# A change to a kernel

A Trainium2 kernel in raw Bass. Each change is traced through the code before it is run; then its result is given, and at the end why.

## The inputs

From the reference program:

~~~python
D_MODEL = 1024
BATCH = 1
SEQ = 1024
DEPTH = 2
N_EVEN = (DEPTH + 1) // 2
N_ODD = DEPTH // 2
LRU_WIDTH = 512
LRU_BLOCKS = 8
LRU_BLOCK = LRU_WIDTH // LRU_BLOCKS
LRU_CONV = 4
LRU_C = 8.0
MLA_HEADS = 8
Q_LORA = 256
KV_LORA = 128
QK_NOPE = 64
QK_ROPE = 32
V_HEAD = 64
ROPE_THETA = 10000.0
Q_BLOCK = 128
EVEN_IN = 2 * LRU_WIDTH + Q_LORA + KV_LORA + QK_ROPE
EVEN_MIX = LRU_WIDTH + MLA_HEADS * V_HEAD
M_HEADS = 4
M_QK = 128
M_V = 256
M_CHUNK = 64
GATE_CAP = 15.0
ODD_IN = 2 * M_HEADS * M_QK + 2 * M_HEADS * M_V + 2 * M_HEADS
ODD_MIX = M_HEADS * M_V
D_FF = 2816
FFN_CONV = 3
EPS = 1e-6
kernel_name = "hybrid_rglru_mla_mlstm_convffn"
~~~

The reference program's inputs, by name, type and shape:

~~~text
x: float32 [1, 1024, 1024]
positions: int32 [1, 1024]
e_norm_g: float32 [1, 1024]
e_w_in: float32 [1, 1024, 1440]
e_lru_conv_w: float32 [1, 4, 512]
e_lru_conv_b: float32 [1, 512]
e_lru_w_a: float32 [1, 8, 64, 64]
e_lru_b_a: float32 [1, 8, 64]
e_lru_w_x: float32 [1, 8, 64, 64]
e_lru_b_x: float32 [1, 8, 64]
e_lru_lambda: float32 [1, 512]
e_q_norm_g: float32 [1, 256]
e_w_qb: float32 [1, 256, 768]
e_kv_norm_g: float32 [1, 128]
e_w_kvb: float32 [1, 128, 1024]
e_w_out: float32 [1, 1024, 1024]
o_norm_g: float32 [1, 1024]
o_w_in: float32 [1, 1024, 3080]
o_b_igate: float32 [1, 4]
o_b_fgate: float32 [1, 4]
o_out_norm_g: float32 [1, 1024]
o_w_out: float32 [1, 1024, 1024]
f_norm_g: float32 [2, 1024]
f_w_up: float32 [2, 1024, 5632]
f_conv_w: float32 [2, 3, 5632]
f_conv_b: float32 [2, 5632]
f_w_down: float32 [2, 2816, 1024]
final_norm_g: float32 [1024]
~~~

## The kernel

This version passes the check below. Parts that the changes do not touch are left out, as marked.

~~~python
from contextlib import ExitStack
import numpy as np
import concourse.bass as bass
from concourse import mybir
ALU = mybir.AluOpType
ACT = mybir.ActivationFunctionType
F32 = mybir.dt.float32
F32R = mybir.dt.float32r
I32 = mybir.dt.int32
AX_X = mybir.AxisListType.X
P = 128
D = 1024
S = 1024
HALF = 512
KT = D // P
TT = S // P
EPS = 1e-6
LRU_W = 512
LRU_T = LRU_W // P
# ... lines 20 to 22 left out
NOPE, ROPE, VH = 64, 32, 64
QK = NOPE + ROPE
# ... lines 25 to 27 left out
GATE_CAP = 15.0
D_FF = 2816
FT = D_FF // P
FG = FT // 2
RING = 4
STAGE = 2
T_L0_OUT = 2 * LRU_T + 4
T_FFN0 = T_L0_OUT + KT
T_L1 = T_FFN0 + 3 * FT
T_L1_V = T_L1 + 2 * MH
T_L1_O = T_L1_V + 8
T_L1_OUT = T_L1_O + KT
T_FFN1 = T_L1_OUT + KT
# ... lines 41 to 48 left out
NPAR = _n
C_ID, C_ONE, C_TRI, C_MASKQ, C_MASKS, C_ROPE = 0, P, 2 * P, 3 * P, 4 * P, 5 * P
# ... lines 51 to 60 left out
        self.eng, self.sem, self.n, self.shift = eng, sem, 0, 0
    def link(self, ins):
        ins.then_inc(self.sem, 1)
        self.n += 1
        self.eng.wait_ge(self.sem, self.shift + self.n)
    def add(self, ins):
        ins.then_inc(self.sem, 1)
        self.n += 1
        return self.n
# ... lines 70 to 77 left out
def build(nc, wt, xt, pos, par, con, wqb, wkvb, wlru, wg, spill, out, upto=4):
    with ExitStack() as ctx:
# ... lines 80 to 82 left out
        def sem(name):
            if name not in sems:
                sems[name] = ctx.enter_context(nc.semaphore(name))
            return sems[name]
# ... lines 87 to 89 left out
        KB = 1024
# ... lines 91 to 97 left out
        ahi = at("ahi", 40 * KB, [P, KT, S], F32R)
        alo = at("alo", 72 * KB, [P, KT, S], F32R)
# ... lines 100 to 102 left out
        pars = at("pars", c0, [P, NPAR])
# ... lines 104 to 108 left out
        sq = at("sq", nw, [P, 2, S])
        xnf = at("xnf", nw + 8 * KB, [P, 2, S])
        acc = at("acc", nw + 16 * KB, [P, S])
        diag = at("diag", nw + 16 * KB, [P, S])
        sqb = at("sqb", sh, [P, 2, S])
        diagb = at("diagb", sh + 8 * KB, [P, S])
        hT = at("hT", sh, [P, KT, S])
# ... lines 116 to 132 left out
        lat = at("lat", x0, [P, 3, S])
# ... lines 134 to 141 left out
        hid_hi = at("hid_hi", sh + 32 * KB, [P, 2, S], F32R)
        hid_lo = at("hid_lo", sh + 40 * KB, [P, 2, S], F32R)
        upg = at("upg", sh + 48 * KB, [P, S + 2])
        upv = at("upv", sh + 52 * KB + 32, [P, S + 2])
        cvg = at("cvg", sh + 56 * KB + 64, [P, S])
        cvv = at("cvv", sh + 60 * KB + 64, [P, S])
# ... lines 148 to 178 left out
        ident = cons[:, C_ID:C_ID + P]
        ones = cons[:, C_ONE:C_ONE + P]
# ... lines 181 to 183 left out
        std, rstd = small[:, 0:8], small[:, 8:16]
        eps = small[:, 16:17]
# ... lines 186 to 189 left out
        one_col = ones[:, 0:1]
# ... lines 191 to 195 left out
            return [(a, min(4, qt + 1 - a)) for a in range(0, qt + 1, 4)]
# ... lines 197 to 202 stand in the diff
        half_done = sem("half_done")
        block = ctx.enter_context(nc.Block())
        @block.sync
        def _(sp):
            sp.dma_start(cons[:], con).then_inc(sem("const_in"), 16)
            sp.dma_start(pars[:], par).then_inc(sem("const_in"), 16)
            def load(t, n, round_):
                if n is not None:
                    sp.wait_ge(w_ready, n)
                sp.dma_start(stage[:, round_, :], wt[bass.ds(t * P, P), :]).then_inc(w_landed[round_], 16)
            for t in range(STAGE):
                load(t, None, t)
# ... lines 215 to 224 stand in the diff
                slot, st = r % RING, r % STAGE
                pool.wait_ge(w_landed[st], landed)
                if used is not None:
# ... lines 228 to 231 left out
                nc.gpsimd.tensor_tensor(wlo[:, slot, :], stage[:, st, :], whi[:, slot, :].bitcast(F32),
                                        ALU.subtract).then_inc(w_ready, 1)
# ... lines 234 to 236 left out
            with pool.Fori(1, TILES // RING) as i:
                for r in range(RING):
                    split(r, (i * (RING // STAGE) + r // STAGE + 1) * 16, i * RING + r + 1,
# ... lines 240 to 335 stand in the diff
            return ps[:, bank:bank + 2, :].rearrange("p a b -> p (a b)")
        def product3(bank, wcols, slot, rhs_k, k_first, k_last, tok):
            hi, lo = whi[:, slot, wcols], wlo[:, slot, wcols]
# ... lines 339 to 341 left out
        def m_tile(pe, t, slot, banks, evac=None, xn=None):
            pe.wait_ge(w_ready, t + 1)
            for s in range(2):
                if evac is not None:
                    evac(s)
                for k in range(KT):
                    if xn is not None:
                        xn(k, s)
                    mm = product3(ps[:, banks[s], :], slice(k * P, (k + 1) * P), slot,
# ... lines 351 to 378 stand in the diff
                                          (hid_hi[:, j, :], hid_lo[:, j, :]), j == 0, j == 1,
                                          slice(s * HALF, (s + 1) * HALF))
                            if n == 2 * KT - 1:
# ... lines 382 to 387 stand in the diff
                if not last:
# ... lines 389 to 400 stand in the diff
                n -= max(0, min(t, b) - a)
            for f in (T_FFN0, T_FFN1):
# ... lines 403 to 405 left out
        def act_mlp(act, ch, L, t0):
            hb = half_base(t0)
            def evac(n, t, gv, first=False):
                buf = upg if gv == 0 else upv
                if not first:
                    act.wait_ge(sem(L + "conv"), n * 2 + gv - 1)
                for s in range(2):
# ... lines 413 to 416 left out
                    nc.scalar.copy(buf[:, 2 + s * HALF:2 + (s + 1) * HALF],
                                   ps[:, 2 * gv + s, :]).then_inc(sem(L + "up_read"), 1)
            def finish(n, j, down=None):
                act.wait_ge(sem(L + "conv"), n * 2 + 2)
                nc.scalar.activation(cvg[:, :], cvg[:, :], ACT.Silu).then_inc(sem(L + "silu"), 1)
                act.wait_ge(sem(L + "prod"), n + 1)
                if down is not None:
                    act.wait_ge(w_used, down)
                nc.scalar.copy(hid_hi[:, j, :], cvv[:, :]).then_inc(sem(L + "hid_hi"), 1)
# ... lines 426 to 432 stand in the diff
                    finish(g * 2 + 2, 0, down=t + 6)
            for gv in range(2):
                evac(0, t0, gv, first=True)
# ... lines 436 to 439 left out
        def dve_mlp(dve, ch, L, t0, layer, next_norm):
            col = _cols[f"conv{layer}"]
            def conv_step(n, gv, i):
                def w(i):
                    return pars[:, bass.ds(n * 8 + (col + gv * 4 + i), 1)]
                src, dst = (upg, cvg) if gv == 0 else (upv, cvv)
                if i == 0:
                    dve.wait_ge(sem(L + "up_read"), n * 4 + 2 * gv + 2)
# ... lines 448 to 453 left out
                                                   op0=ALU.mult, op1=ALU.add).then_inc(sem(L + "conv"), 1)
            def conv(n, gv):
                for i in range(3):
                    conv_step(n, gv, i)
            def prod(n):
                dve.wait_ge(sem(L + "silu"), n + 1)
                nc.vector.tensor_tensor(cvv[:, :], cvg[:, :], cvv[:, :], ALU.mult).then_inc(sem(L + "prod"), 1)
            def lo(n, j):
                dve.wait_ge(sem(L + "hid_hi"), n + 1)
# ... lines 463 to 472 stand in the diff
                            dve.wait_ge(w_used, t_last + 1)
                        h = hT[:, m, s * HALF:(s + 1) * HALF]
                        nc.vector.tensor_tensor(h, h, ps[:, 4 + n % 4, :], ALU.add).then_inc(sem(L + "added"), 1)
# ... lines 476 to 487 stand in the diff
                    between = {n + 1: lambda n=n: conv_step(g * 2 + 2, 1, n) for n in range(3)}
                    between[7] = lambda: prod(g * 2 + 2)
                add(g, t + (3 if last else 5), last, between)
                if not last:
                    lo(g * 2 + 2, 0)
            dve.sem_inc(sem(L + "added"), 4)
# ... lines 494 to 504 left out
        def m_tiles(pe, t0, count, read, ready):
            with pe.Fori(0, count // 4) as i:
                for b in range(4):
# ... lines 508 to 514 stand in the diff
                for s in range(2):
                    if s == 0:
                        dve.wait_ge(half_done, hb + m + 1)
                    else:
# ... lines 519 to 533 stand in the diff
                    t = i * 4 + 2 * jj
                    m_tile(pe, t, 2 * jj, (0, 1), lambda s: pe.wait_ge(sem("xr_read"), j * 2 + 1),
                           lambda k, s: pe.wait_ge(sem("norm_ready"), s * KT + k + 1))
# ... lines 537 to 547 left out
            pe.wait_ge(sem("xr_read"), 2 * LRU_T + 1)
# ... lines 549 to 560 stand in the diff
            for c in range(TT):
# ... lines 562 to 565 left out
            def project(h, par, part):
# ... lines 567 to 571 left out
                if part < 2:
                    for k in range(2):
                        mm = nc.tensor.matmul(ps[:, 0, :], wh[:, par, k * P:(k + 1) * P], lat[:, k, tok],
# ... lines 575 to 648 left out
            head_pair(HEADS // 2 - 1, last=True)
# ... lines 650 to 658 stand in the diff
                    for k in range(KT):
                        wk, tok = slice(k * P, (k + 1) * P), slice(s * HALF, (s + 1) * HALF)
                        nc.tensor.matmul(ps[:, 4 + s, :], wghi[:, wk], ahi[:, k, tok], start=(k == 0), stop=False)
                        nc.tensor.matmul(ps[:, 4 + s, :], wghi[:, wk], alo[:, k, tok], start=False, stop=False)
                        mm = nc.tensor.matmul(ps[:, 4 + s, :], wglo[:, wk], ahi[:, k, tok], start=False,
                                              stop=(k == KT - 1))
                    mm.then_inc(sem("g_mm"), 1)
            def gates_turn():
                pe.wait_ge(sem("g_in"), 1)
                for c in range(TT):
                    mm = nc.tensor.transpose(ps[:, 6, c * 8:(c + 1) * 8], grow[:, c * P:(c + 1) * P], ident[0:8, 0:8])
# ... lines 670 to 689 left out
            def gates_stabilisers():
                pe.wait_ge(sem("g_MT"), 1)
# ... lines 692 to 698 stand in the diff
                    t = T_L1 + 2 * h + qk
                    m_tile(pe, t, t % RING, (2 * qk, 2 * qk + 1),
# ... lines 701 to 766 left out
            def chunk_turn(c):
                for b in range(2):
# ... lines 769 to 772 left out
                    for i in range(4):
                        h, e = 2 * b + i // 2, i % 2
                        mm = nc.tensor.transpose(ps[:, 7, i * P:(i + 1) * P], mhn[:, h, e * P:(e + 1) * P], ident)
# ... lines 776 to 785 left out
            chunk_turn(TT - 1)
# ... lines 787 to 795 stand in the diff
            for name in ("xr_read", "gelu", "lru_r", "lru_i", "probs"):
# ... lines 797 to 810 stand in the diff
            def lru_par(j, n):
                return pars[:, bass.ds(j * 8 + (_cols["lru"] + n), 1)]
# ... lines 813 to 815 left out
            nc.scalar.activation(tab[64:128, :], lat[64:128, 1, :], ACT.Sin,
                                 scale=cons[64:128, C_ROPE + 3:C_ROPE + 4]).then_inc(sem("tab_ready"), 1)
            with act.Fori(0, LRU_T // 2) as i:
                for jj in range(2):
# ... lines 820 to 839 left out
                    nc.scalar.activation(lc[:, :], lr[:, :], ACT.Exp,
                                         scale=small[:, bass.ds(j + 80, 1)]).then_inc(sem("lru_a"), 1)
                    act.wait_ge(sem("lru_a"), j + 1)
                    nc.scalar.activation(lr[:, :], lr[:, :], ACT.Tanh,
                                         scale=small[:, bass.ds(j + 20, 1)]).then_inc(sem("lru_u"), 1)
                    act.wait_ge(sem("lru_u"), j + 1)
                    nc.scalar.activation(ls[:, :], lr[:, :], ACT.Sqrt).then_inc(sem("lru_sq"), 1)
# ... lines 847 to 850 left out
            def latent(n, t, banks):
                act.wait_ge(w_used, t + 1)
# ... lines 853 to 864 stand in the diff
                nc.scalar.copy(ahi[:, j, :], ylru[:, j, :]).then_inc(sem("lru_hi"), 1)
            for c in range(TT):
                act.wait_ge(sem("v_mm"), c + 1)
                nc.scalar.copy(vtok[:, c, :], ps[:, 2 + c % 2, :]).then_inc(sem("v_read"), 1)
# ... lines 869 to 924 left out
            head_pair(HEADS // 2 - 1, last=True)
# ... lines 926 to 941 stand in the diff
            hb = half_base(T_L1)
            def head_part(h, qk):
                for s in range(2):
                    if s == 0:
                        act.wait_ge(half_done, hb + 2 * h + qk + 1)
                    else:
                        act.wait_ge(w_used, T_L1 + 2 * h + qk + 1)
# ... lines 949 to 1023 left out
            act.wait_ge(w_used, T_L1_OUT)
            for m in range(KT):
                act.wait_ge(sem("y_gated"), 2 * m + 2)
                nc.scalar.copy(ahi[:, m, :].rearrange("p (c t) -> p c t", c=TT),
                               vaug[:, :, m // 2, (m % 2) * P:(m % 2 + 1) * P]).then_inc(sem("L1hi"), 1)
# ... lines 1029 to 1041 stand in the diff
            for name in ("ylru", "xc_ready", "y_read", "o_read"):
                dve.sem_inc(sem(name), 1)
            nc.vector.memset(eps, EPS).then_inc(sem("eps_set"), 1)
            dve.sem_inc(sem("L0res"), 4)
# ... lines 1046 to 1055 left out
            ch.link(nc.vector.tensor_scalar(ang, posf, rc(0), None, ALU.mult))
# ... lines 1057 to 1063 stand in the diff
                elif k == 4:
# ... lines 1065 to 1071 stand in the diff
            ch.link(nc.vector.tensor_tensor(l1, l1, l2, ALU.mult))
# ... lines 1073 to 1084 left out
            with dve.Fori(0, LRU_T // 2) as i:
                ch.enter(i, 2 * 7)
                for jj in range(2):
# ... lines 1088 to 1106 left out
                    ch.link(nc.vector.tensor_tensor_scan(y, lc[:, :], ls[:, :], 0.0, ALU.mult, ALU.add))
                    dve.wait_ge(sem("gelu"), j + 1 + 1)
# ... lines 1109 to 1115 stand in the diff
            dve.wait_ge(w_used, T_L0_OUT)
            dve.wait_ge(sem("tab_ready"), 1)
            a32, b32 = slice(NOPE, QK), slice(QK, P)
            kr = spread_banks(6)
# ... lines 1120 to 1126 stand in the diff
                                               ).then_inc(sem("q_normed"), 1)
            for j in range(LRU_T):
                dve.wait_ge(sem("lru_hi"), j + 1)
                nc.vector.tensor_tensor(alo[:, j, :], ylru[:, j, :], ahi[:, j, :].bitcast(F32),
                                        ALU.subtract).then_inc(sem("lru_split"), 1)
# ... lines 1132 to 1186 left out
            with dve.Fori(0, HEADS // 2 - 1) as p:
                ch.enter(p, 36)
# ... lines 1189 to 1200 stand in the diff
            nc.vector.tensor_tensor(gz, ps[:, 6, 0:8 * TT], pcol("gate_b", 0, 8 * TT), ALU.add
# ... lines 1202 to 1204 left out
            nc.vector.scalar_tensor_tensor(out=ga.rearrange("p (c g) -> p c g", c=TT), in0=tv[:, :, 0:MH],
                                           scalar=GATE_CAP, in1=ps[:, 5, 0:32].rearrange("p (c g) -> p c g", c=TT),
                                           op0=ALU.mult, op1=ALU.add).then_inc(sem("g_a"), 1)
# ... lines 1208 to 1310 left out
            for m in range(KT):
                dve.wait_ge(sem("L1hi"), m + 1)
                nc.vector.tensor_tensor(alo[:, m, :].rearrange("p (c t) -> p c t", c=TT),
# ... lines 1314 to 1327 stand in the diff
def _mlp_tiles(up, down):
    def ups(f):
        return [_m_tile(up, slice(f * P, (f + 1) * P)), _m_tile(up, slice(D_FF + f * P, D_FF + (f + 1) * P))]
    tiles = ups(0)
# ... lines 1332 to 1342 left out
    tiles = []
# ... lines 1344 to 1348 left out
    half = ROPE // 2
# ... lines 1350 to 1400 left out
        parts = [columns(r[g * D_FF:(g + 1) * D_FF]) for g in range(2) for r in rows]
# ... lines 1402 to 1415 left out
    xt = np.ascontiguousarray(a["x"][0].T)
# ... lines 1417 to 1427 left out
~~~

## The check

Each version is built for the chip and then run in the instruction-level simulator with its race detector on. The run must end, and the outputs must be finite and agree with the reference within bounds. A version can fail by a data race, a semaphore race, a deadlock, NaN or inf, wrong values, a read of memory that it has not written, or a refusal by the build. The simulator fills memory that was never written with NaN and refuses most reads of bytes that still belong to an earlier tile. The race detector takes semaphore waits and drains, with what follows from them, as order. Queue order serves between TensorE's matmuls and transposes, except in the row-tile case below; on another engine it does not order a compute instruction's write after an earlier compute instruction's read, whatever the distance. It also counts as data races, when nothing orders them, two engines on one PSUM bank and 32-partition quadrant, reads included; two matmuls from different row tiles of one tiling mode into one bank and quadrant; and two Pool instructions in which different Q7 cores both read or both write the same 16 partitions, the cores being counted from each operand's start partition. A wait on an engine's compute instruction covers its earlier compute instructions. Most reads of SBUF or PSUM bytes last written under another tensor's name are refused, padding included.

## Change 1, to the kernel above

~~~diff
--- before.py
+++ after.py
@@ -197,6 +197,7 @@
         def pcol(name, i, n=1):
             return pars[:, _cols[name] + i:_cols[name] + i + n]
         ps = psum("ps", [P, 8, HALF])
+        all_tokens = [slice(s * HALF, (s + 1) * HALF) for s in range(2)]
         w_landed = [sem(f"w_landed{n}") for n in range(STAGE)]
         w_hi, w_ready, w_used = sem("w_hi"), sem("w_ready"), sem("w_used")
         x_in = [sem(f"x_in{k}") for k in range(KT)]
@@ -215,10 +216,12 @@
             with sp.Fori(1, TILES // STAGE) as i:
                 for r in range(STAGE):
                     load(i * STAGE + r, (i - 1) * STAGE + r + 1, r)
-            for k in range(KT):
-                sp.wait_ge(sem("fin_ready"), k + 1)
-                sp.dma_start(out[k * P:(k + 1) * P, :], hT[:, k, :]).then_inc(sem("out_done"), 16)
-            sp.wait_ge(sem("out_done"), 16 * KT)
+            for s in range(2):
+                for k in range(KT):
+                    sp.wait_ge(sem("fin_ready"), s * KT + k + 1)
+                    sp.dma_start(out[k * P:(k + 1) * P, all_tokens[s]], hT[:, k, all_tokens[s]]
+                                 ).then_inc(sem("out_done"), 16)
+            sp.wait_ge(sem("out_done"), 16 * 2 * KT)
         @block.gpsimd
         def _(pool):
             def split(r, landed, hi_count, used):
@@ -240,96 +243,100 @@
                           (i - 1) * RING + r + 1)
         norms = ["n0", "nk", "nq", "F0n", "n1", "F1n", "nf"]
         small_norms = {"nk": 1, "nq": 2}
-        halves_first = ("n0",)
-        def pieces(name):
-            if name in halves_first:
-                return [(k, slice(s * HALF, (s + 1) * HALF)) for s in range(2) for k in range(KT)]
-            return [(k, slice(0, S)) for k in range(KT)]
+        norm_banks = {"n0": (6, 7), "nk": (0, 1), "nq": (4, 5), "F0n": (6, 7), "n1": (1, 4), "F1n": (6, 7),
+                      "nf": (1, 4)}
+        tile_by_tile = ("nk", "nq", "F0n", "F1n")
+        def units(name):
+            tiles = small_norms.get(name, KT)
+            if name in tile_by_tile:
+                return [(k, s) for k in range(tiles) for s in range(2)]
+            return [(k, s) for s in range(2) for k in range(tiles)]
         def nbase(name, kind):
             before = norms[:norms.index(name)]
             wide = [n for n in before if n not in small_norms]
-            if kind == "sq":
-                return sum(small_norms.get(n, KT + 1) for n in before)
-            if kind == "acc":
-                return (KT - 2) * len(wide)
-            if kind == "mean":
-                return len(before)
-            if kind in ("diag", "bc"):
-                return 2 * len(before)
-            return sum(len(pieces(n)) for n in wide)
-        def pe_mean(pe, name, bank, squares, dg):
-            tiles = small_norms.get(name)
-            def add(src, first, last, c):
-                return nc.tensor.matmul(ps[:, bank, c:c + 1], src[:, c * P:(c + 1) * P], one_col,
-                                        start=first and c == 0, stop=last, skip_group_check=True)
-            if tiles is None:
-                pe.wait_ge(sem("norm_acc"), nbase(name, "acc") + KT - 2)
-                for c in range(TT):
-                    add(acc, True, False, c)
-                for s in range(2):
-                    pe.wait_ge(sem("norm_sq"), nbase(name, "sq") + KT + s)
-                    for c in range(4 * s, 4 * s + 4):
-                        mm = add(squares[:, 1, :], False, True, c)
+            return {"sq": sum(len(units(n)) for n in before), "acc": 2 * (KT - 2) * len(wide),
+                    "half": 2 * len(before), "piece": 2 * KT * len(wide)}[kind]
+        def sq_count(name, k, s):
+            return nbase(name, "sq") + units(name).index((k, s)) + 1
+        def acc_count(name, k, s):
+            return nbase(name, "acc") + [u for u in units(name) if 1 <= u[0] <= KT - 2].index((k, s)) + 1
+        def pe_sums(pe, name, s, squares):
+            bank = norm_banks[name][s]
+            def add(src, first, last):
+                for c in range(4):
+                    mm = nc.tensor.matmul(ps[:, bank, c:c + 1], src[:, (4 * s + c) * P:(4 * s + c + 1) * P], one_col,
+                                          start=first and c == 0, stop=last, skip_group_check=True)
+                return mm
+            if name in small_norms:
+                for k in range(small_norms[name]):
+                    pe.wait_ge(sem("norm_sq"), sq_count(name, k, s))
+                    mm = add(squares[:, k, :], k == 0, k == small_norms[name] - 1)
             else:
-                for k in range(tiles):
-                    pe.wait_ge(sem("norm_sq"), nbase(name, "sq") + k + 1)
-                    for c in range(TT):
-                        mm = add(squares[:, k, :], k == 0, k == tiles - 1, c)
+                pe.wait_ge(sem("norm_acc"), acc_count(name, KT - 2, s))
+                add(acc, True, False)
+                pe.wait_ge(sem("norm_sq"), sq_count(name, KT - 1, s))
+                mm = add(squares[:, (KT - 1) % 2, :], False, True)
             mm.then_inc(sem("norm_mean"), 1)
-            for s in range(2):
-                pe.wait_ge(sem("norm_diag"), nbase(name, "diag") + s + 1)
-                nc.tensor.matmul(ps[:, bank + s, :], ones, dg[:, s * HALF:(s + 1) * HALF],
-                                 start=True, stop=True).then_inc(sem("norm_bc"), 1)
-        def act_squares(act, name, src, squares, ready=None):
-            tiles = small_norms.get(name)
-            scale = float(tiles or KT) ** -0.5 * float(P) ** -0.5
-            for k in range(tiles or KT):
-                if ready is not None:
-                    ready(k)
-                if k >= 2:
-                    act.wait_ge(sem("norm_acc"), nbase(name, "acc") + max(1, k - 2))
-                parts = 2 if tiles is None and k == KT - 1 else 1
-                for s in range(parts):
-                    tok = slice(s * S // parts, (s + 1) * S // parts)
-                    nc.scalar.activation(squares[:, k % 2, tok], src(k)[:, tok], ACT.Square,
-                                         scale=scale).then_inc(sem("norm_sq"), 1)
-        def act_std(act, name, bank):
-            act.wait_ge(sem("norm_mean"), nbase(name, "mean") + 1)
-            nc.scalar.activation(std, ps[:, bank, 0:TT], ACT.Sqrt, bias=eps).then_inc(sem("norm_std"), 1)
-        def act_round(act, name):
-            for n, (k, tok) in enumerate(pieces(name)):
-                act.wait_ge(sem("norm_xn"), nbase(name, "xn") + n + 1)
-                nc.scalar.copy(ahi[:, k, tok], xnf[:, n % 2, 0:tok.stop - tok.start]).then_inc(sem("norm_hi"), 1)
-        def dve_accumulate(dve, name, k):
-            dve.wait_ge(sem("norm_sq"), nbase(name, "sq") + k + 1)
+        def pe_spread(pe, name, s, dg):
+            pe.wait_ge(sem("norm_diag"), nbase(name, "half") + s + 1)
+            nc.tensor.matmul(ps[:, norm_banks[name][s], :], ones, dg[:, all_tokens[s]],
+                             start=True, stop=True).then_inc(sem("norm_bc"), 1)
+        def act_square(act, name, k, s, src, squares):
+            scale = float(small_norms.get(name, KT)) ** -0.5 * float(P) ** -0.5
             if k >= 2:
-                dve.wait_ge(sem("norm_acc"), nbase(name, "acc") + k - 1)
-            nc.vector.tensor_tensor(acc[:, :], sq[:, 0, :] if k == 1 else acc[:, :], sq[:, k % 2, :],
-                                    ALU.add).then_inc(sem("norm_acc"), 1)
-        def dve_factor(dve, ch, name, dg):
-            dve.wait_ge(sem("norm_std"), nbase(name, "mean") + 1)
-            ch.link(nc.vector.reciprocal(rstd, std))
-            for s in range(2):
-                nc.vector.tensor_tensor(dg[:, s * HALF:(s + 1) * HALF].rearrange("p (c t) -> p c t", c=4),
-                                        ident.unsqueeze(1).to_broadcast([P, 4, P]),
-                                        rstd[:, 4 * s:4 * s + 4].unsqueeze(2).to_broadcast([P, 4, P]),
-                                        ALU.mult).then_inc(sem("norm_diag"), 1)
-            dve.wait_ge(sem("norm_bc"), nbase(name, "bc") + 2)
-        def dve_norm(dve, ch, name, gain, bank):
-            dve_factor(dve, ch, name, diag)
-            work = pieces(name)
+                act.wait_ge(sem("norm_acc"), acc_count(name, max(1, k - 2), s))
+            nc.scalar.activation(squares[:, k % 2, all_tokens[s]], src[:, all_tokens[s]], ACT.Square,
+                                 scale=scale).then_inc(sem("norm_sq"), 1)
+        def act_std(act, name, s):
+            act.wait_ge(sem("norm_mean"), nbase(name, "half") + s + 1)
+            nc.scalar.activation(std[:, 4 * s:4 * s + 4], ps[:, norm_banks[name][s], 0:4], ACT.Sqrt,
+                                 bias=eps).then_inc(sem("norm_std"), 1)
+        def act_squares(act, name, ready, std_at=None):
+            for n, (k, s) in enumerate(units(name)):
+                ready(k, s)
+                act_square(act, name, k, s, hT[:, k, :], sq)
+                if n == std_at:
+                    act_std(act, name, 0)
+        def act_round(act, name, std_0=False):
+            if std_0:
+                act_std(act, name, 0)
+            for n in range(2 * KT):
+                if n == 1:
+                    act_std(act, name, 1)
+                act.wait_ge(sem("norm_xn"), nbase(name, "piece") + n + 1)
+                nc.scalar.copy(ahi[:, n % KT, all_tokens[n // KT]], xnf[:, n % 2, 0:HALF]
+                               ).then_inc(sem("norm_hi"), 1)
+        def dve_accumulate(dve, name, k, s):
+            dve.wait_ge(sem("norm_sq"), sq_count(name, k, s))
+            if k >= 2:
+                dve.wait_ge(sem("norm_acc"), acc_count(name, k - 1, s))
+            nc.vector.tensor_tensor(acc[:, all_tokens[s]], (sq[:, 0, :] if k == 1 else acc)[:, all_tokens[s]],
+                                    sq[:, k % 2, all_tokens[s]], ALU.add).then_inc(sem("norm_acc"), 1)
+        def dve_diagonal(dve, ch, name, s, dg):
+            dve.wait_ge(sem("norm_std"), nbase(name, "half") + s + 1)
+            ch.link(nc.vector.reciprocal(rstd[:, 4 * s:4 * s + 4], std[:, 4 * s:4 * s + 4]))
+            nc.vector.tensor_tensor(dg[:, all_tokens[s]].rearrange("p (c t) -> p c t", c=4),
+                                    ident.unsqueeze(1).to_broadcast([P, 4, P]),
+                                    rstd[:, 4 * s:4 * s + 4].unsqueeze(2).to_broadcast([P, 4, P]),
+                                    ALU.mult).then_inc(sem("norm_diag"), 1)
+        def dve_norm(dve, ch, name, gain):
+            work = [(n % KT, all_tokens[n // KT]) for n in range(2 * KT)]
             def lo(n):
                 k, tok = work[n]
-                dve.wait_ge(sem("norm_hi"), nbase(name, "hi") + n + 1)
-                nc.vector.tensor_tensor(alo[:, k, tok], xnf[:, n % 2, 0:tok.stop - tok.start],
-                                        ahi[:, k, tok].bitcast(F32), ALU.subtract).then_inc(sem("norm_ready"), 1)
+                dve.wait_ge(sem("norm_hi"), nbase(name, "piece") + n + 1)
+                nc.vector.tensor_tensor(alo[:, k, tok], xnf[:, n % 2, 0:HALF], ahi[:, k, tok].bitcast(F32),
+                                        ALU.subtract).then_inc(sem("norm_ready"), 1)
             for n, (k, tok) in enumerate(work):
+                if n % KT == 0:
+                    dve.wait_ge(sem("norm_bc"), nbase(name, "half") + n // KT + 1)
                 if n >= 2:
                     lo(n - 2)
-                    dve.wait_ge(sem("norm_ready"), nbase(name, "ready") + n - 1)
-                nc.vector.scalar_tensor_tensor(out=xnf[:, n % 2, 0:tok.stop - tok.start], in0=hT[:, k, tok],
-                                               scalar=pcol(gain, k), in1=spread_banks(bank)[:, tok], op0=ALU.mult,
+                    dve.wait_ge(sem("norm_ready"), nbase(name, "piece") + n - 1)
+                nc.vector.scalar_tensor_tensor(out=xnf[:, n % 2, 0:HALF], in0=hT[:, k, tok], scalar=pcol(gain, k),
+                                               in1=ps[:, norm_banks[name][n // KT], :], op0=ALU.mult,
                                                op1=ALU.mult).then_inc(sem("norm_xn"), 1)
+                if n == 2:
+                    dve_diagonal(dve, ch, name, 1, diag)
             lo(len(work) - 2)
             lo(len(work) - 1)
         def spread_banks(bank):
@@ -351,28 +358,32 @@
                                   (ahi[:, k, :], alo[:, k, :]), k == 0, k == KT - 1,
                                   slice(s * HALF, (s + 1) * HALF))
                 mm.then_inc(half_done if s == 0 else w_used, 1)
-        def two_m_tiles(pe, t, ready):
-            pe.wait_ge(w_ready, t + 2)
-            for k in range(KT):
-                ready(k)
-                for n in range(2):
-                    for s in range(2):
+        def normed_tiles(pe, t, name, count=2):
+            pe.wait_ge(w_ready, t + count)
+            for s in range(2):
+                for k in range(KT):
+                    if s == 0 and k == 4:
+                        pe_spread(pe, name, 1, diag)
+                    pe.wait_ge(sem("norm_ready"), nbase(name, "piece") + s * KT + k + 1)
+                    for n in range(count):
                         mm = product3(ps[:, 2 * n + s, :], slice(k * P, (k + 1) * P), (t + n) % RING,
-                                      (ahi[:, k, :], alo[:, k, :]), k == 0, k == KT - 1,
-                                      slice(s * HALF, (s + 1) * HALF))
+                                      (ahi[:, k, :], alo[:, k, :]), k == 0, k == KT - 1, all_tokens[s])
                         if k == KT - 1:
                             mm.then_inc(half_done if s == 0 else w_used, 1)
-        def pe_mlp(pe, L, t0):
+        def pe_mlp(pe, L, t0, next_norm):
             up_read, added = sem(L + "up_read"), sem(L + "added")
             def up(t, slot, n, gv):
                 m_tile(pe, t, slot, (2 * gv, 2 * gv + 1),
                        lambda s: pe.wait_ge(up_read, n * 4 + 2 * gv + s - 3))
-            def down(t, slots, g):
+            def down(t, slots, g, last):
                 pe.wait_ge(w_ready, t + 2)
-                pe.wait_ge(sem(L + "hid"), g * 2 + 2)
-                for m in range(KT):
-                    for s in range(2):
-                        n = m * 2 + s
+                if not last:
+                    pe.wait_ge(sem(L + "hid"), g * 2 + 2)
+                for n in range(2 * KT):
+                    m, s = (n % KT, n // KT) if last else (n // 2, n % 2)
+                    if last and m == 0:
+                        pe.wait_ge(sem(L + "hid"), g * 2 + 2 + s)
+                    if True:
                         pe.wait_ge(added, g * 2 * KT + (n + 1))
                         for j in range(2):
                             mm = product3(ps[:, 4 + n % 4, :], slice(m * P, (m + 1) * P), slots[j],
@@ -382,6 +393,8 @@
                                 mm.then_inc(w_used, 1)
                         if n < 2 * KT - 1:
                             mm.then_inc(sem(L + "down"), 1)
+                        if last and n == KT + 4:
+                            pe_sums(pe, next_norm, 0, sq)
             def pair(t, tm, g, last=False):
                 for gv in range(2):
                     up(t + gv, (tm + gv) % RING, g * 2 + 1, gv)
@@ -389,12 +402,14 @@
                     for gv in range(2):
                         up(t + 2 + gv, (tm + 2 + gv) % RING, g * 2 + 2, gv)
                 d = 2 if last else 4
-                down(t + d, ((tm + d) % RING, (tm + d + 1) % RING), g)
-            two_m_tiles(pe, t0, lambda k: pe.wait_ge(sem("norm_ready"), nbase(L + "n", "ready") + k + 1))
+                down(t + d, ((tm + d) % RING, (tm + d + 1) % RING), g, last)
+            normed_tiles(pe, t0, L + "n")
             with pe.Fori(0, (FG - 1) // 2) as i:
                 for j in range(2):
                     pair(i * 12 + (t0 + 2 + 6 * j), (t0 + 2 + 6 * j) % RING, i * 2 + j)
             pair(t0 + 2 + 6 * (FG - 1), (t0 + 2 + 6 * (FG - 1)) % RING, FG - 1, last=True)
+            pe_spread(pe, next_norm, 0, diag)
+            pe_sums(pe, next_norm, 1, sq)
         def half_base(t):
             n = t
             for a, b in ((T_L1_V, T_L1_V + 8),):
@@ -426,7 +441,17 @@
             def pair(t, g, last=False):
                 for gv in range(2):
                     evac(g * 2 + 1, t, gv)
-                finish(g * 2 + 1, 1)
+                    if last and gv == 0:
+                        n = g * 2 + 1
+                        act.wait_ge(sem(L + "conv"), n * 2 + 1)
+                        nc.scalar.activation(cvg[:, :], cvg[:, :], ACT.Silu).then_inc(sem(L + "silu"), 1)
+                if last:
+                    for s in range(2):
+                        act.wait_ge(sem(L + "prod"), n + 1 + s)
+                        nc.scalar.copy(hid_hi[:, 1, all_tokens[s]], cvv[:, all_tokens[s]]
+                                       ).then_inc(sem(L + "hid_hi"), 1)
+                else:
+                    finish(g * 2 + 1, 1)
                 if not last:
                     for gv in range(2):
                         evac(g * 2 + 2, t + 2, gv)
@@ -463,10 +488,23 @@
                 nc.vector.tensor_tensor(hid_lo[:, j, :], cvv[:, :], hid_hi[:, j, :].bitcast(F32),
                                         ALU.subtract).then_inc(sem(L + "hid"), 1)
                 dve.wait_ge(sem(L + "hid"), n + 1)
+            def last_half(n, s):
+                tok, w = all_tokens[s], [pars[:, n * 8 + col + 4 + i:n * 8 + col + 5 + i] for i in range(4)]
+                dve.wait_ge(sem(L + "up_read"), n * 4 + 3 + s)
+                dst = cvv[:, tok]
+                ch.link(nc.vector.tensor_scalar(dst, upv[:, tok], w[0], w[3], ALU.mult, ALU.add))
+                for i in (1, 2):
+                    ch.link(nc.vector.scalar_tensor_tensor(out=dst, in0=upv[:, tok.start + i:tok.stop + i], scalar=w[i],
+                                                           in1=dst, op0=ALU.mult, op1=ALU.add))
+                dve.wait_ge(sem(L + "silu"), n + 1)
+                nc.vector.tensor_tensor(dst, cvg[:, tok], dst, ALU.mult).then_inc(sem(L + "prod"), 1)
+                dve.wait_ge(sem(L + "hid_hi"), n + 1 + s)
+                nc.vector.tensor_tensor(hid_lo[:, 1, tok], dst, hid_hi[:, 1, tok].bitcast(F32),
+                                        ALU.subtract).then_inc(sem(L + "hid"), 1)
             def add(g, t_last, last, between):
-                for m in range(KT):
-                    for s in range(2):
-                        n = m * 2 + s
+                for n in range(2 * KT):
+                    m, s = (n % KT, n // KT) if last else (n // 2, n % 2)
+                    if True:
                         if n < 2 * KT - 1:
                             dve.wait_ge(sem(L + "down"), g * (2 * KT - 1) + (n + 1))
                         else:
@@ -476,12 +514,19 @@
                         if n in between:
                             between[n]()
                     if last and m >= 2:
-                        dve_accumulate(dve, next_norm, m - 1)
+                        dve_accumulate(dve, next_norm, m - 1, s)
+                    if last and n == KT + 6:
+                        dve_diagonal(dve, ch, next_norm, 0, diag)
             def pair(t, g, last=False):
-                for gv in range(2):
-                    conv(g * 2 + 1, gv)
-                prod(g * 2 + 1)
-                lo(g * 2 + 1, 1)
+                if last:
+                    conv(g * 2 + 1, 0)
+                    for s in range(2):
+                        last_half(g * 2 + 1, s)
+                else:
+                    for gv in range(2):
+                        conv(g * 2 + 1, gv)
+                    prod(g * 2 + 1)
+                    lo(g * 2 + 1, 1)
                 between = {}
                 if not last:
                     conv(g * 2 + 2, 0)
@@ -508,7 +553,7 @@
                     m_tile(pe, i * 4 + (t0 + b), (t0 + b) % RING, (2 * (b % 2), 2 * (b % 2) + 1),
                            lambda s: pe.wait_ge(read, i * 8 + (2 * b + s + 1)),
                            ready if b == 0 else None)
-        def dve_out(dve, L, t0, x_count, next_norm):
+        def dve_out(dve, ch, L, t0, x_count, next_norm):
             hb = half_base(t0)
             for m in range(KT):
                 dve.wait_ge(x_in[m], x_count)
@@ -519,15 +564,19 @@
                         dve.wait_ge(w_used, t0 + m + 1)
                     h = hT[:, m, s * HALF:(s + 1) * HALF]
                     nc.vector.tensor_tensor(h, h, ps[:, 2 * (m % 2) + s, :], ALU.add).then_inc(sem(L + "res"), 1)
-                if m >= 2:
-                    dve_accumulate(dve, next_norm, m - 1)
+                    if m >= 2:
+                        dve_accumulate(dve, next_norm, m - 1, s)
+            dve_diagonal(dve, ch, next_norm, 0, diag)
         @block.tensor
         def _(pe):
             for name in ("lru_pre", "yt"):
                 pe.sem_inc(sem(name), 1)
             pe.sem_inc(sem("o"), 2)
             pe.wait_ge(sem("const_in"), 32)
-            pe_mean(pe, "n0", 6, sq, diag)
+            pe_sums(pe, "n0", 0, sq)
+            pe_spread(pe, "n0", 0, diag)
+            pe_sums(pe, "n0", 1, sq)
+            pe_spread(pe, "n0", 1, diag)
             with pe.Fori(0, LRU_T // 2) as i:
                 for jj in range(2):
                     j = i * 2 + jj
@@ -549,12 +598,18 @@
             m_tile(pe, t, t % RING, (0, 1))
             pe.wait_ge(sem("gelu"), LRU_T + 1)
             m_tile(pe, t + 1, (t + 1) % RING, (2, 3))
-            pe_mean(pe, "nk", 0, sqb, diagb)
+            for s in range(2):
+                pe_sums(pe, "nk", s, sqb)
+            for s in range(2):
+                pe_spread(pe, "nk", s, diagb)
             pe.wait_ge(sem("lru_r"), LRU_T + 1)
             m_tile(pe, t + 2, (t + 2) % RING, (4, 5))
             pe.wait_ge(sem("lru_i"), LRU_T + 1)
             m_tile(pe, t + 3, (t + 3) % RING, (6, 7))
-            pe_mean(pe, "nq", 4, sqb, diagb)
+            for s in range(2):
+                pe_sums(pe, "nq", s, sqb)
+            for s in range(2):
+                pe_spread(pe, "nq", s, diagb)
             pe.wait_ge(sem("wb_in"), 32)
             pe.wait_ge(sem("kv_normed"), 1)
             wv = wkvb_s[:, :].rearrange("p (h e) -> p h e", h=HEADS)[:, :, NOPE:NOPE + VH]
@@ -650,9 +705,10 @@
             pe.wait_ge(sem("lru_split"), LRU_T)
             pe.wait_ge(sem("y_read"), len(turns) * (HEADS // 2) + 1)
             m_tiles(pe, T_L0_OUT, KT, sem("L0res"), None)
-            pe_mean(pe, "F0n", 6, sq, diag)
-            pe_mlp(pe, "F0", T_FFN0)
-            pe_mean(pe, "n1", 4, sq, diag)
+            for s in range(2):
+                pe_sums(pe, "F0n", s, sq)
+            pe_spread(pe, "F0n", 0, diag)
+            pe_mlp(pe, "F0", T_FFN0, "n1")
             def gate_product():
                 pe.wait_ge(sem("wg_split"), 1)
                 for s in range(2):
@@ -692,7 +748,7 @@
                 nc.tensor.transpose(ps[:, 7, 256:288], gMT[0:32, :], ident[0:32, 0:32]).then_inc(sem("g_M"), 1)
             behind = [None, None, gates_turn, gates_sum, gates_rows, gates_ends, gates_spread,
                       gates_stabilisers]
-            two_m_tiles(pe, T_L1, lambda k: pe.wait_ge(sem("norm_ready"), nbase("n1", "ready") + k + 1))
+            normed_tiles(pe, T_L1, "n1")
             gate_product()
             for h in range(1, MH):
                 for qk in range(2):
@@ -787,9 +843,11 @@
             pe.wait_ge(sem("m_y"), 8 * TT)
             m_tiles(pe, T_L1_O, KT, sem("sigo"), None)
             m_tiles(pe, T_L1_OUT, KT, sem("L1res"), lambda k, s: pe.wait_ge(sem("L1mix"), k + 1))
-            pe_mean(pe, "F1n", 6, sq, diag)
-            pe_mlp(pe, "F1", T_FFN1)
-            pe_mean(pe, "nf", 0, sq, diag)
+            for s in range(2):
+                pe_sums(pe, "F1n", s, sq)
+            pe_spread(pe, "F1n", 0, diag)
+            pe_mlp(pe, "F1", T_FFN1, "nf")
+            pe_spread(pe, "nf", 1, diag)
         @block.scalar
         def _(act):
             ch = Chain(act, sem("act_chain"))
@@ -797,14 +855,14 @@
                 act.sem_inc(sem(name), 1)
             act.sem_inc(sem("pt_read"), 2)
             act.dma_start(posi[64:128, :], pos[64:128, :]).then_inc(sem("pos_in"), 16)
-            for k in range(KT):
-                act.dma_start(hT[:, k, :], xt[k * P:(k + 1) * P, :]).then_inc(x_in[k], 16)
+            for s in range(2):
+                for k in range(KT):
+                    act.dma_start(hT[:, k, all_tokens[s]], xt[k * P:(k + 1) * P, all_tokens[s]]).then_inc(x_in[k], 16)
             act.dma_start(wlru_s[:], wlru).then_inc(sem("wlru_in"), 16)
             act.dma_start(wkvb_s[:], wkvb).then_inc(sem("wb_in"), 16)
             act.wait_ge(sem("const_in"), 32)
             act.wait_ge(sem("eps_set"), 1)
-            act_squares(act, "n0", lambda k: hT[:, k, :], sq, lambda k: act.wait_ge(x_in[k], 16))
-            act_std(act, "n0", 6)
+            act_squares(act, "n0", lambda k, s: act.wait_ge(x_in[k], 16 * (s + 1)), KT + 1)
             act_round(act, "n0")
             act.wait_ge(sem("lam_abs"), 1)
             nc.scalar.activation(l1, l0, ACT.Exp).then_inc(sem("lam_exp"), 1)
@@ -853,12 +911,18 @@
                 nc.scalar.copy(lat[:, n, :], spread_banks(banks)).then_inc(sem("lat_in"), 1)
             latent(2, t, 0)
             act.wait_ge(sem("lat_in"), 1)
-            act_squares(act, "nk", lambda k: lat[:, 2, :], sqb)
+            for s in range(2):
+                act_square(act, "nk", 0, s, lat[:, 2, :], sqb)
             latent(0, t + 1, 2)
-            act_std(act, "nk", 0)
+            for s in range(2):
+                act_std(act, "nk", s)
             latent(1, t + 2, 4)
-            act_squares(act, "nq", lambda k: lat[:, k, :], sqb, lambda k: act.wait_ge(sem("lat_in"), k + 2))
-            act_std(act, "nq", 4)
+            for k in range(2):
+                act.wait_ge(sem("lat_in"), k + 2)
+                for s in range(2):
+                    act_square(act, "nq", k, s, lat[:, k, :], sqb)
+            for s in range(2):
+                act_std(act, "nq", s)
             act.wait_ge(w_used, T_L0_OUT)
             for j in range(LRU_T):
                 act.wait_ge(sem("ylru"), j + 1 + 1)
@@ -926,16 +990,13 @@
             act.wait_ge(sem("o"), 8 * HEADS + 2)
             for k in range(KT):
                 act.dma_start(hT[:, k, :], xt[k * P:(k + 1) * P, :]).then_inc(x_in[k], 16)
-            act_squares(act, "F0n", lambda k: hT[:, k, :], sq, lambda k: act.wait_ge(sem("L0res"), 2 * k + 6))
-            act_std(act, "F0n", 6)
-            act_round(act, "F0n")
+            act_squares(act, "F0n", lambda k, s: act.wait_ge(sem("L0res"), 2 * k + s + 5))
+            act_round(act, "F0n", std_0=True)
             act_mlp(act, ch, "F0", T_FFN0)
             last_added = 2 * KT * (FG - 1) + 4
-            act_squares(act, "n1", lambda k: hT[:, k, :], sq,
-                        lambda k: act.wait_ge(sem("F0added"), last_added + 2 * k + 2))
+            act_squares(act, "n1", lambda k, s: act.wait_ge(sem("F0added"), last_added + KT * s + k + 1), KT + 5)
             act.dma_start(spill, hT[:, :, :].rearrange("p a b -> p (a b)")).then_inc(sem("spilled"), 16)
             act.dma_start(wgs[:], wg).then_inc(sem("wg_in"), 16)
-            act_std(act, "n1", 4)
             act_round(act, "n1")
             act.wait_ge(sem("wg_in"), 16)
             nc.scalar.copy(wghi[:], wgs[:]).then_inc(sem("wg_hi"), 1)
@@ -1029,13 +1090,11 @@
             act.wait_ge(sem("L1mix"), KT)
             for k in range(KT):
                 act.dma_start(hT[:, k, :], spill[:, k * S:(k + 1) * S]).then_inc(x_in[k], 16)
-            act_squares(act, "F1n", lambda k: hT[:, k, :], sq, lambda k: act.wait_ge(sem("L1res"), 2 * k + 6))
-            act_std(act, "F1n", 6)
-            act_round(act, "F1n")
+            act_squares(act, "F1n", lambda k, s: act.wait_ge(sem("L1res"), 2 * k + s + 5))
+            act_round(act, "F1n", std_0=True)
             act_mlp(act, ch, "F1", T_FFN1)
-            act_squares(act, "nf", lambda k: hT[:, k, :], sq,
-                        lambda k: act.wait_ge(sem("F1added"), last_added + 2 * k + 2))
-            act_std(act, "nf", 0)
+            act_squares(act, "nf", lambda k, s: act.wait_ge(sem("F1added"), last_added + KT * s + k + 1), KT + 5)
+            act_std(act, "nf", 1)
         @block.vector
         def _(dve):
             ch = Chain(dve, sem("dve_chain"))
@@ -1057,7 +1116,7 @@
             ch.link(nc.vector.tensor_scalar(posf, ang, 1.0 / TWO_PI, rc(1), ALU.mult, ALU.add))
             ch.link(nc.vector.tensor_scalar(posf, posf, MAGIC, MAGIC, ALU.add, ALU.subtract))
             for k in range(1, KT - 1):
-                dve_accumulate(dve, "n0", k)
+                dve_accumulate(dve, "n0", k, 0)
                 if k <= 3:
                     ch.link(nc.vector.scalar_tensor_tensor(out=ang, in0=posf, scalar=-(RED1, RED2, RED3)[k - 1],
                                                            in1=ang, op0=ALU.mult, op1=ALU.add))
@@ -1065,7 +1124,11 @@
                     ch.link(nc.vector.tensor_scalar(ang, ang, rc(2), SIN_MAX, ALU.add, ALU.min))
                 elif k == 5:
                     nc.vector.tensor_scalar(ang, ang, -SIN_MAX, None, ALU.max).then_inc(sem("angles"), 1)
-            dve_norm(dve, ch, "n0", "e_g", 6)
+            for k in range(1, KT - 1):
+                dve_accumulate(dve, "n0", k, 1)
+                if k == 2:
+                    dve_diagonal(dve, ch, "n0", 0, diag)
+            dve_norm(dve, ch, "n0", "e_g")
             dve.wait_ge(sem("lam_exp"), 1)
             ch.link(nc.vector.tensor_scalar(l2, l1, 2.0, None, ALU.add))
             ch.link(nc.vector.reciprocal(l2, l2))
@@ -1109,7 +1172,9 @@
                     nc.vector.tensor_tensor(y, y, lg[:, :], ALU.mult).then_inc(sem("ylru"), 1)
             ch.leave(LRU_T // 2)
             dve.wait_ge(sem("lat_in"), 1)
-            dve_factor(dve, ch, "nk", diagb)
+            for s in range(2):
+                dve_diagonal(dve, ch, "nk", s, diagb)
+            dve.wait_ge(sem("norm_bc"), nbase("nk", "half") + 2)
             nc.vector.scalar_tensor_tensor(out=lat[:, 2, :], in0=lat[:, 2, :], scalar=pcol("kv_g", 0),
                                            in1=spread_banks(0), op0=ALU.mult, op1=ALU.mult
                                            ).then_inc(sem("kv_normed"), 1)
@@ -1120,7 +1185,9 @@
             nc.vector.tensor_tensor(rt1[a32, :], kr[a32, :], tab[a32, :], ALU.mult)
             ch.link(nc.vector.tensor_tensor(rt2[a32, :], kr[b32, :], tab[b32, :], ALU.mult))
             nc.vector.tensor_tensor(kpe[a32, :], rt1[a32, :], rt2[a32, :], ALU.add).then_inc(sem("kpe_ready"), 1)
-            dve_factor(dve, ch, "nq", diagb)
+            for s in range(2):
+                dve_diagonal(dve, ch, "nq", s, diagb)
+            dve.wait_ge(sem("norm_bc"), nbase("nq", "half") + 2)
             for k in range(2):
                 nc.vector.scalar_tensor_tensor(out=lat[:, k, :], in0=lat[:, k, :], scalar=pcol("q_g", k),
                                                in1=spread_banks(4), op0=ALU.mult, op1=ALU.mult
@@ -1189,12 +1256,12 @@
                 head_pair(p)
             ch.leave(HEADS // 2 - 1)
             head_pair(HEADS // 2 - 1, last=True)
-            dve_out(dve, "L0", T_L0_OUT, 32, "F0n")
-            dve_norm(dve, ch, "F0n", "f_g0", 6)
+            dve_out(dve, ch, "L0", T_L0_OUT, 48, "F0n")
+            dve_norm(dve, ch, "F0n", "f_g0")
             dve_mlp(dve, ch, "F0", T_FFN0, 0, "n1")
             dve.sem_inc(sem("sigo"), 4)
             dve.sem_inc(sem("L1res"), 4)
-            dve_norm(dve, ch, "n1", "o_g", 4)
+            dve_norm(dve, ch, "n1", "o_g")
             dve.wait_ge(sem("wg_hi"), 1)
             nc.vector.tensor_tensor(wglo[:], wgs[:], wghi[:].bitcast(F32), ALU.subtract).then_inc(sem("wg_split"), 1)
             dve.wait_ge(sem("g_pre"), 1)
@@ -1314,14 +1381,18 @@
                                         vaug[:, :, m // 2, (m % 2) * P:(m % 2 + 1) * P],
                                         ahi[:, m, :].bitcast(F32).rearrange("p (c t) -> p c t", c=TT),
                                         ALU.subtract).then_inc(sem("L1mix"), 1)
-            dve_out(dve, "L1", T_L1_OUT, 48, "F1n")
-            dve_norm(dve, ch, "F1n", "f_g1", 6)
+            dve_out(dve, ch, "L1", T_L1_OUT, 64, "F1n")
+            dve_norm(dve, ch, "F1n", "f_g1")
             dve_mlp(dve, ch, "F1", T_FFN1, 1, "nf")
-            dve_factor(dve, ch, "nf", diag)
-            for k in range(KT):
-                nc.vector.scalar_tensor_tensor(out=hT[:, k, :], in0=hT[:, k, :], scalar=pcol("fin_g", k),
-                                               in1=spread_banks(0), op0=ALU.mult, op1=ALU.mult
-                                               ).then_inc(sem("fin_ready"), 1)
+            for s in range(2):
+                dve.wait_ge(sem("norm_bc"), nbase("nf", "half") + s + 1)
+                for k in range(KT):
+                    h = hT[:, k, all_tokens[s]]
+                    nc.vector.scalar_tensor_tensor(out=h, in0=h, scalar=pcol("fin_g", k),
+                                                   in1=ps[:, norm_banks["nf"][s], :], op0=ALU.mult, op1=ALU.mult
+                                                   ).then_inc(sem("fin_ready"), 1)
+                    if s == 0 and k == 2:
+                        dve_diagonal(dve, ch, "nf", 1, diag)
 def _m_tile(w, cols):
     k = w.shape[0] // P
     return w[:, cols].reshape(k, P, P).transpose(1, 0, 2).reshape(P, k * P)
~~~

### Trace

1. Hunks in order.
- `all_tokens`: two 512-column slices.
- sync: the output leaves by (s, k), 16 DMAs on `out_done`.
- Norm helpers: work per half, one bank per half from `norm_banks`; semaphores `norm_sq`, `norm_acc`, `norm_mean`, `norm_std`, `norm_diag`, `norm_bc`, `norm_xn`, `norm_hi`, `norm_ready`.
- `normed_tiles`: s outermost, banks 2n+s, spread of half 1 at k == 4.
- `pe_mlp`: last `down` is s-major, with sums at n = 12.
- `act_mlp` and `dve_mlp`: last odd tile split into halves of `cvv`, `hid_hi[:,1]`, `hid_lo[:,1]`.
- `add` and `dve_out`: accumulation per half.
- PE: call sites for n0, nk, nq, F0n, n1, F1n, nf.
- ACT: `xt` loaded by half into `hT`, two DMAs per `x_in[k]`; call sites.
- DVE: call sites, `x_count` 48 and 64, final scaling by half.

2. Norm counts. `units("n0")` is s-major: sq(7,0)=8, sq(0,1)=9, sq(7,1)=16; acc(6,0)=6, acc(6,1)=12. `units("F0n")` is k-major: sq(7,0)=15, acc(6,0)=11, acc(6,1)=12, which matches `dve_out` calling (m-1, s). ACT at k=2 waits acc(1,s), at k=4 acc(2,s), at k=7 acc(5,s); each covers the last reader of `sq[:, k%2]` in that half. nk and nq run in unit order too.

3. `acc` and `diag` share nw+16 KB. Can diag half 0 damage live acc? `dve_diagonal(0)` waits `norm_std`, which follows `norm_mean`, which follows the PE reads of acc half 0. Meanwhile acc for s=1 uses the other 2 KB of the row. Half 1 is guarded likewise. Both names write their bytes before reading them.

4. n0 startup, deadlock question. ACT does `act_std` 0 after unit n=9, (1,1). PE sums 0 need acc 6 and sq 8, both available. DVE does acc(1,1), then acc(2,1) after square (2,1), then diagonal 0. PE goes spread 0, sums 1, spread 1. In `dve_norm`, piece 2 needs `lo(0)`, hence hi 1, which ACT gives before its n=1 `act_std` 1; diagonal 1 follows piece 2. The cycle does not close.

5. `normed_tiles` for n1 uses bank 1 for s=1, n=0, and bank 1 holds the spread of half 0. The first such matmul waits `norm_ready` 9, which is `lo(8)`, after DVE pieces 0 to 7 have read bank 1. Spread 1 goes to bank 4. `gate_product` writes bank 4 only after `wg_split`, which DVE issues after `dve_norm`. No conflict.

6. Last FFN pair. With n = 2(FG-1)+1, `prod`, `hid_hi` and `hid` rise to n+1 and then n+2; ACT, DVE and PE wait n+1+s. `last_half(…,0)` reads `upv` columns 0 to 513; ACT's half 0 fills 2 to 513 and `up_read` n*4+3 is its count. The early Silu waits `conv` 2n+1, after both cvg halves. The missing last `conv` increment has no waiter in the printed code.

7. Last `down`: at n=12 PE waits acc(6,0), made at DVE n=7, and sq(7,0), whose input is added by `last_added+8`. Bank 1 was evacuated before `hid`. ACT `act_std` 0 comes after unit 13, (5,1), needing `last_added+14`. DVE at n=14 has already added 15 tiles, accumulates (5,1), then waits std. PE sums 0 wait for nothing later. Sums 1 go to bank 4 after acc(6,1), made at DVE n=15, beyond its read of bank 4 at n=12. This closes for n1 and nf.

8. nk and nq: sums in banks 0/1 and 4/5 follow squares that follow the evacuation of those banks. Spread s waits `norm_diag`, so `act_std` has read that bank. `sqb` is rewritten after both means, `diagb` after `norm_bc` +2.

9. Final output: `fin_ready` is s*8+k+1 in DVE order; each DMA reads the half just finished. The single wait on `out_done` is for 256 = 16·2·8, the whole total, so the order of completion is irrelevant there.

10. Input loads. ACT issues
`act.dma_start(hT[:, k, all_tokens[s]], ...).then_inc(x_in[k], 16)` for s=0, k=0..7, then s=1, k=0..7, with no wait between. Both DMAs of one k add 16 to the same `x_in[k]`. The reader is `act.wait_ge(x_in[k], 16 * (s + 1))`. For k=0, s=0 the wait is for 16 while the total in flight is 32. Which increments can meet it? Either DMA's.

11. Does queue order close it? The Trainium skill's DMA page says completion is not FIFO per issuing engine, that two DMAs in flight on one semaphore can fill each other's count, and that one semaphore is needed per in-flight slot. Nothing between the issue loop and the first wait makes half 1 follow half 0: the loop issues all sixteen, then waits `const_in` and `eps_set`. So increments of half 1's DMA can help fill the 16 while part of half 0 of `hT[:, 0, :]` is missing, and the Square then reads `hT[:, 0, 0:512]` unordered. The old code had one DMA per `x_in[k]` here. The wait for 32 is sound.

12. Later `x_in` counts: 32 + 16 = 48 and 64, one DMA in flight each, issued after the 32 was seen. `const_in` is waited only at its total 32, and `w_landed` is split by stage, with reloads gated on `w_ready`.

13. Forecast: banks, halves and counts hold. The fault is the partial wait of 16 on `x_in[k]` with two unordered DMAs in flight, present on every schedule at the start of the kernel. It is an ambiguous semaphore wait first, with a data race on `hT` as its consequence. The only way to a pass is a detector that orders DMAs of one queue, which the stated rules do not grant.

Verdict before the run: it fails with a semaphore race (chance of passing: 14 in 100).

### Result

The version failed with a semaphore race.

~~~text
SemaphoreRace: Activation (I-6009) waits for semaphore $105 x_in0 >= 16, which can be met by Activation (I-5988) (incremented it to 16) and also by Activation (I-5996) (incremented it to 32): on hardware the wait may pass after either.
~~~

## Trying a fix

Steps 10 and 11 found it. Semaphore $105 is `x_in0`; the wait for 16, I-6009, is the first-half wait for k=0. I-5988 and I-5996 are the half 0 and half 1 loads of that tile, eight issues apart, each adding 16.

~~~diff
--- before.py
+++ after.py
@@ -856,12 +856,17 @@
             act.sem_inc(sem("pt_read"), 2)
             act.dma_start(posi[64:128, :], pos[64:128, :]).then_inc(sem("pos_in"), 16)
-            for s in range(2):
-                for k in range(KT):
-                    act.dma_start(hT[:, k, all_tokens[s]], xt[k * P:(k + 1) * P, all_tokens[s]]).then_inc(x_in[k], 16)
+            def load_half(k, s):
+                act.dma_start(hT[:, k, all_tokens[s]], xt[k * P:(k + 1) * P, all_tokens[s]]).then_inc(x_in[k], 16)
+            def half_landed(k, s):
+                act.wait_ge(x_in[k], 16 * (s + 1))
+                if s == 0:
+                    load_half(k, 1)
+            for k in range(KT):
+                load_half(k, 0)
             act.dma_start(wlru_s[:], wlru).then_inc(sem("wlru_in"), 16)
             act.dma_start(wkvb_s[:], wkvb).then_inc(sem("wb_in"), 16)
             act.wait_ge(sem("const_in"), 32)
             act.wait_ge(sem("eps_set"), 1)
-            act_squares(act, "n0", lambda k, s: act.wait_ge(x_in[k], 16 * (s + 1)), KT + 1)
+            act_squares(act, "n0", half_landed, KT + 1)
             act_round(act, "n0")
             act.wait_ge(sem("lam_abs"), 1)
~~~

Each half 1 load is now issued behind the wait for 16 on its own `x_in[k]`, so only half 0 can meet that wait, and 32 counts both. The totals of 48 and 64 stay, and no semaphore is added. Units 0 to 7 issue every second load before unit 8 waits for one, so no new deadlock. The remaining risk is a second fault in the reordered norms or the halved FFN tail, hidden by this early stop. Chance of passing: 83 in 100.

The patched version passed the check.

The pass confirms that holding each half 1 load behind the wait for 16 removes the ambiguity; the patched version was not run on a chip. It cures the fault but adds more order than needed. Each second load is now issued only after the first half of its tile has landed, and it also stands in ACT's order behind `const_in`, `eps_set` and the waits and Squares of earlier tiles. A separate semaphore per half would let all sixteen loads be in flight together. If the later reloads then count on one of the two, the `x_count` values are 32 and 48.

## Why change 1 failed

The deciding rule is in the message and in the Trainium skill's page on DMA: completion is not FIFO per issuing engine, so a wait below the total of the DMAs in flight on one semaphore does not say which has landed. The kernel before the change was safe here because each `x_in[k]` had one DMA in flight. A chip would be exposed too, since the Square could read part of half 0 before it lands; not run.

The trace in hindsight. Steps 10 and 11 decided it, and they hold. The result settles the doubt left in step 13: the checker does not take the issue order of these two DMAs as an order of their increments. The data race on `hT` that step 13 calls a consequence was not reported; the run stopped at the semaphore. The patched version keeps the per-half banks, the acc and diag sharing and the last-pair split of steps 3 to 9, and its pass agrees with what they conclude. It also keeps the counts 48 and 64 of step 12. The remark on the last `conv` increment in step 6 is confined to the printed code.

To carry over. When several DMAs increment one semaphore, as after a split, check every wait below their total. If a DMA that such a wait does not mean to count can be in flight with the one that it does, neither the issue order nor the queue tells which one met it.
